# Two-layer hybrid network: S5, LRU, SSD and retention mixers with FFN

A Trainium2 kernel in Tile, and a series of changes to it. Each change is traced through the code, then its result is given.

Activations are kept as eight 128-partition tiles of 640 tokens, processed in halves of 320 columns. Each of the two layers runs a norm, four mixers written as generators and stepped in the order of `ORDER`, an output projection, a second norm and a gated FFN in four groups. The weights and activations of `col_tile` are split into a high and a low float32r part, and `mm3` sums three matmuls per product into PSUM banks. Pages of SBUF and banks of PSUM are handed out by tag; `Eng` adds a scheduling edge from the first write of each such page or bank to the previous first write of the same tag. All semaphores come from the tile framework, which follows reads and writes of each tile.

## The inputs

The reference program's inputs, by name, type and shape:

~~~text
x_prompt: float32 [1, 128, 1024]
x_sample: float32 [1, 512, 1024]
state_ssd: float32 [1, 2, 2, 4, 64, 64]
state_ret: float32 [1, 2, 2, 4, 64, 64]
state_s5: float32 [1, 2, 2, 16, 64, 2]
state_lru: float32 [1, 2, 2, 256]
c: float32 [1, 1024]
c_ctx: float32 [1024]
norm1_w: float32 [2, 1024]
norm2_w: float32 [2, 1024]
mod_w: float32 [2, 1024, 6144]
mod_b: float32 [2, 6144]
w_in: float32 [2, 1024, 2568]
ssd_conv_w: float32 [2, 4, 512]
ssd_conv_b: float32 [2, 512]
ssd_dt_bias: float32 [2, 2, 4]
ssd_a_log: float32 [2, 2, 4]
ssd_d: float32 [2, 4]
ssd_norm_w: float32 [2, 256]
ret_gn_w: float32 [2, 256]
s5_lam_re: float32 [2, 2, 16, 64]
s5_lam_im: float32 [2, 2, 16, 64]
s5_log_step: float32 [2, 2, 16]
s5_b_re: float32 [2, 16, 64, 16]
s5_b_im: float32 [2, 16, 64, 16]
s5_c_re: float32 [2, 16, 16, 64]
s5_c_im: float32 [2, 16, 16, 64]
s5_d: float32 [2, 256]
s5_glu_w: float32 [2, 256, 512]
lru_conv_w: float32 [2, 4, 256]
lru_conv_b: float32 [2, 256]
lru_wa: float32 [2, 2, 4, 64, 64]
lru_ba: float32 [2, 2, 4, 64]
lru_wx: float32 [2, 2, 4, 64, 64]
lru_bx: float32 [2, 2, 4, 64]
lru_lambda: float32 [2, 2, 256]
w_out: float32 [2, 1024, 1024]
ffn_w_up: float32 [2, 1024, 5632]
ffn_conv_w: float32 [2, 3, 2816]
ffn_conv_b: float32 [2, 2816]
ffn_w_down: float32 [2, 2816, 1024]
final_norm_w: float32 [1024]
~~~

## The kernel

This version passes the check below. Parts that the changes do not touch are left out, as marked.

~~~python
from contextlib import ExitStack
import numpy as np
import concourse.bass as bass
import concourse.tile as tile
from concourse import mybir
from concourse._compat import with_exitstack
F32 = mybir.dt.float32
F32R = mybir.dt.float32r
I32 = mybir.dt.int32
AF = mybir.ActivationFunctionType
ALU = mybir.AluOpType
PSUM = bass.MemoryType.PSUM
DRAM = bass.MemoryType.DRAM
P = 128
NT = 640
PGW = 648
P0, S0 = 2, 133
EPS = 1e-6
L = 2
HALF = ((0, 320), (320, 320))
SEG = (((0, 128, P0), (128, 192, S0)), ((0, 320, S0 + 192),))
CSEG = (((0, 128, 1), (128, 192, 0)), ((0, 320, 0),))
GRP = (6, 6, 6, 4)
NF = 22
TB = 161
RAWS, SPLITS = 4, 5
_PAR = [
# ... lines 28 to 31 left out
PAR = {}
# ... lines 33 to 36 left out
NPAR = _o
_CST = [
    ("idn", 128), ("ones", 128), ("triU", 128), ("triL", 128), ("cen", 128), ("j64", 128),
    ("rdec", 512), ("rrow", 512), ("rtail", 8), ("rcd", 4),
]
CST = {}
_o = 0
for _n, _w in _CST:
    CST[_n] = (_o, _w)
    _o += _w
NCST = _o
@with_exitstack
def hybrid_kernel(ctx: ExitStack, tc: tile.TileContext, I, O, dbg=None):
    nc = tc.nc
    fresh, last = {}, {}
    sec = ["start"]
    class Eng:
        def __init__(self, e):
            self.e = e
        def __getattr__(self, name):
            f = getattr(self.e, name)
            def call(*a, **k):
                r = f(*a, **k)
                if dbg is not None and hasattr(r, "ins"):
                    dbg[r.ins.name] = sec[0]
                out = a[0] if a else k.get("out", k.get("out_ap"))
                tag = fresh.pop(out.tensor.name, None)
                if tag is not None:
                    ins = r.ins
                    if tag in last:
                        tc.add_manual_dep(ins, last[tag], mybir.DependencyInfo(
                            mybir.DependencyClass.NoSync, mybir.DependencyReason.SCHED_ONLY), reason="tiles in order")
                    last[tag] = ins.name
                return r
            return call
    V, G, A, T, SP = Eng(nc.vector), Eng(nc.gpsimd), Eng(nc.scalar), Eng(nc.tensor), Eng(nc.sync)
    def pool(name, bufs=1, **kw):
        return ctx.enter_context(tc.tile_pool(name=name, bufs=bufs, **kw))
    cst = pool("cst")
    pgp = pool("pg")
    wp = pool("wp", 3)
    smp = pool("sm")
    chp = pool("ch", 2)
    psp = pool("ps", 1, space=PSUM)
    drm = pool("drm", space=DRAM)
    PAGES = {"A": 12, "B": 12, "C": 12, "Y": 8, "H": 16}
    BANKS = {"mm": 3, "a": 1, "b": 2, "c": 1, "mod": 1}
    def page(tag, dt=F32, name="pg"):
        t = pgp.tile([P, PGW], dt, tag=tag, name=name, bufs=PAGES[tag])
        fresh[t.tensor.name] = tag
        return t
    def paged(tag, shape, name, dt=F32):
        n = int(np.prod(shape))
        t = page(tag, dt, name)[:, :n]
        if len(shape) == 1:
            return t
        names = "abcd"[:len(shape)]
        return t.rearrange(f"p ({' '.join(names)}) -> p {' '.join(names)}", **dict(zip(names[1:], shape[1:])))
    def bank(tag):
        t = psp.tile([P, 512], F32, tag=tag, name=tag, bufs=BANKS[tag])
        fresh[t.tensor.name] = tag
        return t
    def r2f(ap):
        return ap.bitcast(F32)
    ct = cst.tile([P, NCST], F32, name="ct")
    SP.dma_start(ct, I["cst"])
    def C(name):
        o, w = CST[name]
        return ct[:, o:o + w]
    par = []
    for l in range(L):
        t = cst.tile([P, NPAR], F32, name=f"par{l}")
        SP.dma_start(t, I["par"][l])
        par.append(t)
    glob = cst.tile([P, 24], F32, name="glob")
    SP.dma_start(glob, I["glob"])
    c_eps = cst.tile([P, 1], F32, name="c_eps")
    V.memset(c_eps, EPS)
    c_tiny = cst.tile([P, 1], F32, name="c_tiny")
    V.memset(c_tiny, 1e-30)
    idn = C("idn")
    def pr(l, name, i=0, n=None):
        o, w = PAR[name]
        return par[l][:, o + i:o + (w if n is None else i + n)]
    x = [None] * 8
    xd = [drm.tile([8, P, NT], F32, name=f"xd{l}") for l in range(L)]
    def load_x(l):
        for k in range(8):
            x[k] = page("B", name="x")[:, :NT]
            SP.dma_start(x[k], I["x"][k] if l == 0 else xd[l][k])
    lo_eng = [G, V]
    lo_i = [0]
    def wsplit(ap, n, cut=512):
        out = []
        for c0 in range(0, n, cut):
            w = min(cut, n - c0)
            raw = wp.tile([P, 512], F32, tag="raw", name="raw", bufs=RAWS)
            SP.dma_start(raw[:, :w], ap[:, c0:c0 + w])
            hi = wp.tile([P, 512], F32R, tag="hi", name="hi", bufs=SPLITS)
            lo = wp.tile([P, 512], F32R, tag="lo", name="lo", bufs=SPLITS)
            A.copy(hi[:, :w], raw[:, :w])
            lo_i[0] += 1
            lo_eng[lo_i[0] % len(lo_eng)].tensor_tensor(lo[:, :w], raw[:, :w], r2f(hi[:, :w]), op=ALU.subtract)
            out.append((c0, c0 + w, hi, lo))
        return out
    def split(src, hi, lo, eng=None):
        A.copy(hi, src)
        (eng or G).tensor_tensor(lo, src, r2f(hi), op=ALU.subtract)
    def mm3(ps, wh, wl, mh, ml, first, last):
        T.matmul(ps, wh, mh, start=first, stop=False)
        T.matmul(ps, wh, ml, start=False, stop=False)
        T.matmul(ps, wl, mh, start=False, stop=last)
    def col_tile(w, act, nk=8, width=128, halves=(0, 1), col=None):
        col = col or (lambda k: k * width)
        old = sec[0]
        sec[0] = old + "*"
        out = [bank("mm") for _ in halves]
        for c0, c1, hi, lo in w:
            ks = [k for k in range(nk) if c0 <= col(k) < c1]
            for ps, h in zip(out, halves):
                o, n = HALF[h]
                for k in ks:
                    c = slice(col(k) - c0, col(k) - c0 + width)
                    mm3(ps[:width, :n], hi[:, c], lo[:, c], act[k][0][:, o:o + n], act[k][1][:, o:o + n],
                        k == 0, k == nk - 1)
        sec[0] = old
        return out
    def first_tiles(units, act):
        ws = [wsplit(u, 1024) for u in units]
        out = [[] for _ in ws]
        for h in range(2):
            for w, o in zip(ws, out):
                o += col_tile(w, act, halves=(h,))
        return out
    s4 = cst.tile([P, 8, 32], F32, name="s4")
    G.memset(s4, 0.0)
    A.activation(s4[:, :, 0:2], glob[:, 8:24].rearrange("p (k c) -> p k c", c=2), AF.Silu)
    modT = [[cst.tile([P, 8, 2], F32, name=f"mod{l}_{c}") for c in range(6)] for l in range(L)]
    def mod_units(l, c):
        ps = bank("mod")
        for k in range(8):
            for i in range(2):
                raw = wp.tile([P, 512], F32, tag="raw", name="raw", bufs=RAWS)
                SP.dma_start(raw, I["mod_w"][l, c, k, :, 512 * i:512 * i + 512])
                j = 2 * (k % 2) + i
                T.matmul(ps[32 * j:32 * j + 32, :], s4[:, k, :], raw, start=k < 2, stop=k > 5,
                         tile_position=(0, 32 * j))
            if k < 7:
                yield
        tt = smp.tile([P, 16, 32], F32, tag="modtt", name="modtt")
        V.transpose(tt, ps.rearrange("p (b r) -> p b r", r=32))
        tl = smp.tile([64, 16, 2], F32, tag="modtl", name="modtl")
# ... lines 189 to 195 left out
        V.tensor_tensor(dst, dst, pr(l, "mod_b", c * 8, 8).unsqueeze(2).to_broadcast([P, 8, 2]), op=ALU.add)
        yield
    fill = []
    def mod_queue(l, chunks):
        for c in chunks:
            fill.append(mod_units(l, c))
    def filler(n=1):
        old = sec[0]
        sec[0] = "mod"
        while n and fill:
            try:
                next(fill[0])
                n -= 1
            except StopIteration:
                fill.pop(0)
        sec[0] = old
    def drain():
        while fill:
            filler()
    amul = [[cst.tile([P, 8, 2], F32, name=f"am{l}_{i}") for i in range(2)] for l in range(L)]
    def mod_scale(l, i):
        nw = pr(l, "norm1" if i == 0 else "norm2")
        am = amul[l][i]
        V.scalar_tensor_tensor(am, modT[l][1 + 3 * i], 1.0,
                               nw.unsqueeze(2).to_broadcast([P, 8, 2]), op0=ALU.add, op1=ALU.mult)
        V.tensor_scalar(am, am, -0.5, None, op0=ALU.mult)
    def rsqrt_of(ms, q, p, out):
        A.activation(q, ms, AF.Abs_reciprocal_sqrt, bias=c_eps)
        V.scalar_tensor_tensor(p, ms, EPS, q, op0=ALU.add, op1=ALU.mult)
        V.tensor_tensor(p, p, q, op=ALU.mult)
        V.scalar_tensor_tensor(out, p, -3.0, q, op0=ALU.add, op1=ALU.mult)
    class Norm:
        def __init__(self):
            self.acc = page("Y", name="nacc")
            self.rs = page("Y", name="nrs")
        def add(self, k, h):
            o, n = HALF[h]
            acc = self.acc[:, o:o + n]
            if k == 0:
                A.activation(acc, x[k][:, o:o + n], AF.Square, scale=1.0 / 32.0)
                return
            sq = page("Y", name="nsq")[:, :n]
            A.activation(sq, x[k][:, o:o + n], AF.Square, scale=1.0 / 32.0)
            if k < 7:
                V.tensor_tensor(acc, acc, sq, op=ALU.add)
                return
            ps = bank("mod")[:, :n]
            T.matmul(ps, C("ones"), acc, start=True, stop=False)
            T.matmul(ps, C("ones"), sq, start=False, stop=True)
            rsqrt_of(ps, acc, sq, self.rs[:, o:o + n])
        def apply(self, l, i, h, hh):
            am, sh = amul[l][i], modT[l][3 * i]
            o, n = HALF[h]
            for k in range(8):
                t = chp.tile([P, 320], F32, tag="nt", name="nt")
                hi, lo = [v[:, o:o + n] for v in hh[k]]
                for a, w, c in CSEG[h]:
                    w = slice(a, a + w)
                    V.scalar_tensor_tensor(t[:, w], x[k][:, o:o + n][:, w], am[:, k, c:c + 1], self.rs[:, o:o + n][:, w],
                                           op0=ALU.mult, op1=ALU.mult)
                for a, w, c in CSEG[h]:
                    w = slice(a, a + w)
                    A.activation(hi[:, w], t[:, w], AF.Identity, bias=sh[:, k, c:c + 1])
                for a, w, c in CSEG[h]:
                    w = slice(a, a + w)
                    if k % 2:
                        A.activation(t[:, w], t[:, w], AF.Identity, bias=sh[:, k, c:c + 1])
                    else:
                        V.scalar_tensor_tensor(lo[:, w], t[:, w], sh[:, k, c:c + 1], r2f(hi[:, w]),
                                               op0=ALU.add, op1=ALU.subtract)
                if k % 2:
                    G.tensor_tensor(lo, t[:, :n], r2f(hi), op=ALU.subtract)
    def h_pages():
        return [(page("H", F32R, "hhi"), page("H", F32R, "hlo")) for _ in range(8)]
    def residual(m, h, ps, gate):
        o, n = HALF[h]
        for a, w, c in CSEG[h]:
            xs = x[m][:, o + a:o + a + w]
            V.scalar_tensor_tensor(xs, ps[:, a:a + w], gate[:, m, c:c + 1], xs, op0=ALU.mult, op1=ALU.add)
    def zero_pads(pg):
        G.memset(pg[:, 0:2], 0.0)
        G.memset(pg[:, 130:133], 0.0)
        G.memset(pg[:, 645:648], 0.0)
    EVP = 400
    def evac(pss, pg, rows=P):
        with tc.high_priority(EVP):
            for h in range(2):
                o, n = HALF[h]
                A.copy(pg[:rows, o:o + n], pss[h][:rows, :n])
    def evac_padded(pss, pg):
        zero_pads(pg)
        with tc.high_priority(EVP):
            for h in range(2):
                for a, w, d in SEG[h]:
                    A.copy(pg[:, d:d + w], pss[h][:, a:a + w])
    def conv(src, dst, w, b, left, ntap, act=True):
        n = 643
        for i in range(ntap):
            s = src[:, 2 + i - left:2 + i - left + n]
            d = dst[:, 2:2 + n]
            if i == 0 and act:
                A.activation(d, s, AF.Identity, scale=w[:, i:i + 1], bias=b)
            elif i == 0:
                V.tensor_scalar(d, s, w[:, i:i + 1], b, op0=ALU.mult, op1=ALU.add)
            else:
                V.scalar_tensor_tensor(d, s, w[:, i:i + 1], d, op0=ALU.mult, op1=ALU.add)
    cnt = [0]
    def sm(shape, dt=F32):
        cnt[0] += 1
        n = int(np.prod(shape))
        t = smp.tile([P, n], dt, tag=f"s16_{cnt[0] % 22}" if n <= 16 else f"s40_{cnt[0] % 12}", name="s")
        return t if len(shape) == 1 else t.rearrange("p (a b) -> p a b", b=shape[1])
    def s_tt(a, b, op, out=None):
        out = sm(a.shape[1:]) if out is None else out
        V.tensor_tensor(out, a, b, op=op)
        return out
    def s_ts(a, s0, op0, s1=None, op1=None, out=None, dt=F32):
        out = sm(a.shape[1:], dt) if out is None else out
        if op1 is None:
            V.tensor_scalar(out, a, s0, None, op0=op0)
        else:
            V.tensor_scalar(out, a, s0, s1, op0=op0, op1=op1)
        return out
    def s_stt(a, s, b, op0, op1, out=None):
        out = sm(a.shape[1:]) if out is None else out
        V.scalar_tensor_tensor(out, a, s, b, op0=op0, op1=op1)
        return out
    M_, A_, S_ = ALU.mult, ALU.add, ALU.subtract
    MAGIC = 12582912.0
    def s_exp(xin, out=None):
        xc = s_ts(xin, 88.0, ALU.min, -87.0, ALU.max)
        k = s_ts(xc, 1.4426950408889634, M_, MAGIC, A_)
        s_ts(k, MAGIC, S_, out=k)
        r = s_stt(k, -0.693359375, xc, M_, A_, out=xc)
        s_stt(k, 2.12194440e-4, r, M_, A_, out=r)
        p = s_ts(r, 1.0 / 5040.0, M_)
        for c in (1.0 / 720, 1.0 / 120, 1.0 / 24, 1.0 / 6, 0.5, 1.0):
            p = s_stt(p, c, r, A_, M_, out=p)
        p = s_ts(p, 1.0, A_, out=p)
        e = s_ts(k, 127.0, A_, 8388608.0, M_, dt=I32)
        return s_tt(p, e.bitcast(F32), M_, out=out)
    def s_log1p(t, out=None):
        d = s_ts(t, 2.0, A_)
        V.reciprocal(d, d)
        s = s_tt(t, d, M_, out=d)
        s2 = s_tt(s, s, M_)
        p = s_ts(s2, 1.0 / 17, M_)
        for c in (1.0 / 15, 1.0 / 13, 1.0 / 11, 1.0 / 9, 1.0 / 7, 1.0 / 5, 1.0 / 3):
            p = s_stt(p, c, s2, A_, M_, out=p)
        p = s_stt(p, 1.0, s, A_, M_, out=p)
        return s_ts(p, 2.0, M_, out=out)
    def s_softplus(xin, sign=1.0, out=None):
        y = s_ts(xin, sign, M_)
        na = s_stt(y, -1.0, y, M_, ALU.min)
        e = s_exp(na, out=na)
        lg = s_log1p(e)
        return s_stt(y, 0.0, lg, ALU.max, A_, out=out)
    def s_sincos(th):
# ... lines 354 to 380 left out
        return s_tt(co, sc, M_), s_tt(si, ss, M_)
    def s_cmul(a, b, out=None, conj=False):
        o = (sm(a[0].shape[1:]), sm(a[0].shape[1:])) if out is None else out
        t1 = s_tt(a[0], b[0], M_)
        t2 = s_tt(a[1], b[1], M_)
        t3 = s_tt(a[0], b[1], M_)
        t4 = s_tt(a[1], b[0], M_)
        s_tt(t1, t2, A_ if conj else S_, out=o[0])
        if conj:
            s_tt(t4, t3, S_, out=o[1])
        else:
            s_tt(t3, t4, A_, out=o[1])
        return o
    s5d = []
    for l in range(L):
        s5d.append((drm.tile([8, P, 512], F32, name=f"wb{l}"), drm.tile([8, P, 640], F32, name=f"wc{l}"),
                    drm.tile([8, P, 2, 2, TB], F32, name=f"tb{l}")))
    s5m4 = [cst.tile([P, 16], F32, name=f"s5m4_{l}") for l in range(L)]
    s5x0 = [cst.tile([P, 2, 16, 2], F32, name=f"s5x0_{l}") for l in range(L)]
    s5ph = [cst.tile([P, 2, 16], F32, name=f"s5ph_{l}") for l in range(L)]
    def s5_prep(l):
        wb, wc, tb = s5d[l]
        def keep(name, shape):
            return smp.tile([P] + shape, F32, tag=f"k_{name}", name=name)
# ... lines 405 to 506 left out
                def bc(t, n):
                    return t[:, o:o + 4].unsqueeze(2).to_broadcast([P, 4, n])
                def big(tag):
                    return paged("C", [4, 4, 32], tag)
# ... lines 511 to 518 left out
                def wide(t):
                    return t.unsqueeze(2).to_broadcast([P, 4, 4, 32])
                def pw(t):
                    return t[:, o:o + 4, :].unsqueeze(3).to_broadcast([P, 4, 4, 32])
# ... lines 523 to 574 left out
    def s5_mixer(l, hh, y):
# ... lines 576 to 596 left out
        fin = smp.tile([P, 2, 2, 8], F32, tag="s5fin", name="s5fin")
# ... lines 598 to 671 left out
        st = smp.tile([P, 2, 2, 8], F32, tag="s5st", name="s5st")
# ... lines 673 to 678 left out
        for i in range(2):
            for h in range(2):
                o, n = HALF[h]
                t = chp.tile([P, 320], F32, tag="nt", name="glut")
# ... lines 683 to 692 left out
    def lru_mixer(l, hh, y):
# ... lines 694 to 696 left out
        kk = smp.tile([P, 4], F32, tag="lkk", name="lkk")
        s_softplus(pr(l, "lam"), -1.0, out=kk)
        V.tensor_scalar(kk, kk, 2.0, None, op0=M_)
        k2 = smp.tile([P, 4], F32, tag="lk2", name="lk2")
        V.tensor_scalar(k2, kk, -2.0, None, op0=M_)
        hb = smp.tile([P, 8], F32, tag="lhb", name="lhb")
        V.tensor_scalar(hb[:, 0:4], pr(l, "lba"), 0.5, None, op0=M_)
        V.tensor_scalar(hb[:, 4:8], pr(l, "lbx"), 0.5, None, op0=M_)
        st = smp.tile([P, 2, 2], F32, tag="lst", name="lst")
        n = 644
        hs = []
        for i in range(2):
            yield
            pss = col_tile(wsplit(I["w_in"][l, i], 1024), hh)
            raw = page("A", name="lraw")
            evac_padded(pss, raw)
            xr = page("A", name="lxc")
            conv(raw, xr, pr(l, "lcw", 4 * i, 4), pr(l, "lcb", i, 1), 2, 4)
            G.memset(xr[:, 645:646], 0.0)
            for d in range(2):
                o = 2 * d + i
                gt = []
                for ax in range(2):
                    t = page("A", name="lg")
                    for h in range(2):
                        ps = bank("a")
                        T.matmul(ps[:, 0:322], gw[d][:, ax, i, :], xr[:, 2 + 322 * h:324 + 322 * h], start=True, stop=True)
                        A.activation(t[:, 2 + 322 * h:324 + 322 * h], ps[:, 0:322], AF.Tanh, scale=0.5,
                                     bias=hb[:, 4 * ax + o:4 * ax + o + 1])
# ... lines 726 to 736 left out
                hp = gt[1]
                ini = pr(l, "lri", o, 1)
                if d == 0:
                    G.tensor_copy(th[:, 130:131], ini)
                    V.tensor_tensor_scan(hp[:, 2:2 + n], tr, th, 0.0, op0=M_, op1=A_)
                    G.tensor_copy(st[:, d, i:i + 1], hp[:, 129:130])
                    h0 = hp
                else:
                    G.memset(tr[:, 643:644], 0.0)
                    G.tensor_copy(th[:, 643:644], ini)
                    V.tensor_tensor_scan(hp[:, 2:2 + n][:, ::-1], tr[:, ::-1], th[:, ::-1], 0.0, op0=M_, op1=A_)
                    G.tensor_copy(st[:, d, i:i + 1], hp[:, 2:3])
                    V.tensor_tensor(hp[:, 2:646], hp[:, 2:646], h0[:, 2:646], op=A_)
            hs.append(hp)
        SP.dma_start(O["st_lru"][l], st)
        yield
        for i in range(2):
            for a, w, s in ((0, 128, P0), (128, 512, S0)):
                G.tensor_tensor(y[i][:, a:a + w], y[i][:, a:a + w], hs[i][:, s:s + w], op=M_)
    def gates(l, hh, units, out, func):
        for i in range(2):
            yield
            pss = col_tile(wsplit(I["w_in"][l, units[i]], 1024), hh)
            for h in range(2):
                o, w = HALF[h]
                with tc.high_priority(EVP):
                    A.activation(out[i][:, o:o + w], pss[h][:, :w], func)
        yield
    def chunk_cols(k):
        return P0 if k == 0 else S0 + 128 * (k - 1)
    def halves_tile(tag, name):
        z = [paged(tag, [5, 128], name) for _ in range(2)]
        for g in range(2):
            G.memset(z[g][:, :, 64 - 64 * g:128 - 64 * g], 0.0)
        return z
    def tokens(src, cols, tag, put):
        for k0, n in ((0, 1), (1, 4)):
            ps = bank(tag)
            for k in range(n):
                c = cols(k0 + k)
                T.transpose(ps[:, 128 * k:128 * k + 128], src[:, c:c + 128], idn)
            put(ps[:, 0:128 * n].rearrange("p (k c) -> p k c", c=128), k0, n)
    def enter_states(tag, btag, src, t, lhs, rhs, cd, out):
        S = [paged(tag, [4, 128], "S") for _ in range(2)]
# ... lines 781 to 783 left out
        for d in range(2):
            ps = bank(btag)
            for j in range(4):
                k = 0 if j == 0 else j if d == 0 else 5 - j
                T.matmul(ps[:, 128 * j:128 * j + 128], lhs[:, k], rhs[d][:, k], start=True, stop=True)
            blk = [slice(64 * g, 64 * g + 64) for g in range(2)]
            for j in range(3):
# ... lines 791 to 798 left out
    def ssd_mixer(l, hh, y):
        dr = smp.tile([P, 8, 8], F32, tag="dtraw", name="dtraw")
        SP.dma_start(dr, I["w_dt"][l].rearrange("p (k c) -> p k c", c=8))
        dw = smp.tile([P, 8, 16], F32R, tag="dtw", name="dtw")
        V.tensor_copy(dw[:, :, 0:8], dr)
        V.tensor_tensor(dw[:, :, 8:16], dr, r2f(dw[:, :, 0:8]), op=S_)
        yield
        dtc = page("C", name="dtc")
        old = sec[0]
        sec[0] = old + "*"
        for o, n in HALF:
            ps = bank("mm")
# ... lines 811 to 813 left out
            A.copy(dtc[0:16, o:o + n], ps[:16, :n])
        sec[0] = old
        ps = bank("c")
        for t in range(5):
            T.transpose(ps[:, 16 * t:16 * t + 16], dtc[0:16, 128 * t:128 * t + 128], idn[0:16, 0:16])
        raw = sm([5, 8])
        pv = ps[:, :80].rearrange("p (a b) -> p a b", b=16)
        V.tensor_tensor(raw, pv[:, :, 0:8], pr(l, "dtb").unsqueeze(1).to_broadcast([P, 5, 8]), op=A_)
        V.tensor_tensor(raw, raw, pv[:, :, 8:16], op=A_)
        dt = smp.tile([P, 40], F32, tag="dt", name="dt")
        s_softplus(raw.rearrange("p a b -> p (a b)"), out=dt)
        dt3 = dt.rearrange("p (a b) -> p a b", b=8)
        na = s_exp(pr(l, "alog"))
        la = smp.tile([P, 5, 8], F32, tag="la", name="la")
        V.tensor_tensor(la, dt3, na.unsqueeze(1).to_broadcast([P, 5, 8]), op=M_)
        V.tensor_scalar(la, la, -1.0, None, op0=M_)
        ps = bank("c")
        T.matmul(ps[:, 0:40], C("triU"), la.rearrange("p a b -> p (a b)"), start=True, stop=True)
        T.matmul(ps[:, 40:80], C("triL"), la.rearrange("p a b -> p (a b)"), start=True, stop=True)
        T.matmul(ps[:, 80:120], C("ones"), la.rearrange("p a b -> p (a b)"), start=True, stop=True)
        cum = smp.tile([P, 5, 8], F32, tag="cum", name="cum")
        pv = ps[:, 0:120].rearrange("p (w a b) -> p w a b", w=3, b=8)
# ... lines 836 to 842 left out
        cd = smp.tile([P, 5, 2, 2], F32, tag="scd", name="scd")
# ... lines 844 to 846 left out
        tw = smp.tile([P, 2, 2, 2, 5], F32, tag="tw", name="tw")
# ... lines 848 to 850 left out
        def conv_tile(u, i):
            pss = col_tile(wsplit(I["w_in"][l, u], 1024), hh)
            rw = page("C", name="sraw")
            evac_padded(pss, rw)
            xc = page("C", name="sxc")
            conv(rw, xc, pr(l, "scw", 4 * i, 4), pr(l, "scb", i, 1), 2, 4)
            A.activation(xc[:, 2:645], xc[:, 2:645], AF.Silu)
            return xc
# ... lines 859 to 868 left out
        so = smp.tile([P, 2, 2, 64], F32, tag="sso", name="sso")
        for t in range(2):
# ... lines 871 to 873 left out
            def put(ps, k0, n):
                for g in range(2):
                    w = slice(64 * g, 64 * g + 64)
                    A.copy(xz[g][:, k0:k0 + n, w], ps[:, :, w])
# ... lines 878 to 884 left out
            S = enter_states("C", "c", I["st_ssd"][l], t, btok, xs, lambda d, k: cd[:, k, d, t:t + 1], so[:, :, t])
# ... lines 886 to 928 left out
        nw = smp.tile([P, 2], F32, tag="snw", name="snw")
# ... lines 930 to 933 left out
        for h in range(2):
# ... lines 935 to 939 left out
            p = chp.tile([P, 320], F32, tag="nt", name="srs")
# ... lines 941 to 944 left out
    def ret_mixer(l, hh, y):
# ... lines 946 to 949 left out
        so = smp.tile([P, 2, 2, 64], F32, tag="rso", name="rso")
# ... lines 951 to 953 left out
        def rotated(u):
            pss = col_tile(wsplit(I["w_in"][l, u], 1024), hh)
            q = page("A", name="rq")
            evac(pss, q)
            sw = page("A", name="rsw")
            V.stream_shuffle(sw[:, :512], q[:, 128:640], swap)
            V.tensor_tensor(sw[:, :512], sw[:, :512], sinp[:, :512], op=M_)
            G.tensor_tensor(q[:, 128:640], q[:, 128:640], cosp[:, :512], op=M_)
            V.tensor_tensor(q[:, 128:640], q[:, 128:640], sw[:, :512], op=A_)
            return q
        def attend(t, q, kx):
# ... lines 965 to 971 left out
            S = enter_states("A", "b", I["st_ret"][l], t, ktok, vs, lambda d, k: rcd[:, d, t:t + 1], so[:, :, t])
# ... lines 973 to 983 left out
            for ks in ((0, 1), (2, 3), (4,)):
                ps = bank("b")
                m = paged("A", [2, 256], "rM")
                for j, k in enumerate(ks):
                    cs = slice(128 * k, 128 * k + 128)
                    for g in range(2):
                        o = 256 * j + 128 * g
                        T.matmul(ps[:, o:o + 128], kx[:, cs], qz[g][:, cs], start=True, stop=True)
                    ms[k] = m[:, j]
                n = len(ks)
                V.tensor_tensor(m[:, 0:n], ps[:, 0:256 * n].rearrange("p (k c) -> p k c", c=256),
                                C("rdec")[:, 256 * t:256 * t + 256].unsqueeze(1).to_broadcast([P, n, 256]), op=M_)
            for k0, n in ((0, 1), (1, 4)):
                ps = bank("b")
                for k in range(k0, k0 + n):
                    out = ps[:, 128 * (k - k0):128 * (k - k0) + 128]
                    for g in range(2):
                        T.matmul(out, vz[t][g][:, k], ms[k][:, 128 * g:128 * g + 128], start=g == 0,
                                 stop=g == 1 and k == 0)
                    if k:
                        for d in range(2):
                            T.matmul(out, S[d][:, k - 1], qe[d][:, k - 1], start=False, stop=d == 1)
                A.copy(y[t][:, 128 * k0:128 * (k0 + n)], ps[:, 0:128 * n])
        yield
        q = rotated(12)
        yield
        kx = rotated(13)
        yield
        units = wsplit(I["w_in"][l, 14], 1024) + wsplit(I["w_in"][l, 15], 1024)
        vz = [halves_tile("B", "vz") for _ in range(2)]
        for c0 in (0, 2, 4):
            n = min(2, 5 - c0)
            ps = bank("b")
            old = sec[0]
            sec[0] = old + "*"
            for c in range(n):
                for k in range(8):
# ... lines 1021 to 1023 left out
                    o = ps[:, 256 * c:256 * c + 256]
                    T.matmul(o, mh, hi[:, w], start=k == 0, stop=False)
                    T.matmul(o, mh, lo[:, w], start=False, stop=False)
                    T.matmul(o, ml, hi[:, w], start=False, stop=k == 7)
            sec[0] = old
            for i in range(2):
                for g in range(2):
# ... lines 1031 to 1033 left out
        attend(0, q, kx)
        yield
        q = rotated(16)
        yield
        kx = rotated(17)
        gg = [page("A", name="rg") for _ in range(2)]
        gt = gates(l, hh, (18, 19), gg, AF.Silu)
        next(gt)
        for _ in range(2):
            yield
            next(gt)
        attend(1, q, kx)
        SP.dma_start(O["st_ret"][l], so)
        nw = smp.tile([P, 2], F32, tag="rnw", name="rnw")
        V.tensor_scalar(nw, pr(l, "gnw"), -0.5, None, op0=M_)
        for t in range(2):
            sq = page("A", name="rsq")
            for h in range(2):
                o, n = HALF[h]
                ps = bank("b")
                T.matmul(ps[:, :n], C("cen"), y[t][:, o:o + n], start=True, stop=True)
                A.copy(y[t][:, o:o + n], ps[:, :n])
                A.activation(sq[:, o:o + n], ps[:, :n], AF.Square)
                ps = bank("b")
                T.matmul(ps[:, :n], C("j64"), sq[:, o:o + n], start=True, stop=True)
                rs = chp.tile([P, 320], F32, tag="nt", name="rrs")
                p = chp.tile([P, 320], F32, tag="nt", name="rrp")
                rsqrt_of(ps[:, :n], sq[:, o:o + n], p, rs)
                V.scalar_tensor_tensor(rs, rs, nw[:, t:t + 1], y[t][:, o:o + n], op0=M_, op1=M_)
                V.tensor_tensor(y[t][:, o:o + n], rs, gg[t][:, o:o + n], op=M_)
    def step(name, g):
        old = sec[0]
        sec[0] = name
        more = next(g, 0) is None
        sec[0] = old
        return more
    ORDER = "s5 ssd lru ssd lru gb ssd gb lru z ssd z ssd ret ret ret ret ret ret ret".split()
    def layer(l, norm):
        sec[0] = f"norm{l}"
        hh = h_pages()
        for h in range(2):
            norm.apply(l, 0, h, hh)
        ys = {n: [page("Y", name="y" + n) for _ in range(2)] for n in ("s5", "lru", "ssd", "ret")}
        gens = {"s5": s5_mixer(l, hh, ys["s5"]), "lru": lru_mixer(l, hh, ys["lru"]), "ssd": ssd_mixer(l, hh, ys["ssd"]),
                "ret": ret_mixer(l, hh, ys["ret"]), "gb": gates(l, hh, (2, 3), ys["lru"], AF.Gelu_apprx_tanh),
                "z": gates(l, hh, (9, 11), ys["ssd"], AF.Silu)}
        for n in gens:
            if n != "ret":
                step(n + str(l), gens[n])
        for i, n in enumerate(ORDER):
            if n == "ret" and "ret" not in ORDER[:i]:
                step(n + str(l), gens[n])
            step(n + str(l), gens[n])
            if i == 0 and l == 0:
                load_x(0)
            if l == 0 and i >= 1:
                filler(2)
        for n in gens:
            assert not step(n + str(l), gens[n])
        drain()
        if l == 0:
            mod_scale(0, 1)
        else:
            load_x(l)
        sec[0] = f"wout{l}"
        def parts(n):
            r = []
            for t in ys[n]:
                h, lo = page("H", F32R, "yhi"), page("H", F32R, "ylo")
                split(t[:, :NT], h[:, :NT], lo[:, :NT], V)
                r.append((h, lo))
            return r
        act = parts("lru") + parts("s5") + parts("ssd")
        for m in range(8):
            pss = col_tile(wsplit(I["w_o1"][l, m], 768, 384), act, nk=6)
            for h in range(2):
                residual(m, h, pss[h], modT[l][2])
        act = parts("ret")
        us = wsplit(I["w_o2"][l, 0], 1024) + wsplit(I["w_o2"][l, 1], 1024)
        norm = Norm()
        h2 = h_pages()
        for h in range(2):
            for m in range(8):
                pss = col_tile([(0, 512) + us[m // 2][2:]], act, nk=2, halves=(h,),
                               col=lambda k: (m % 2) * 256 + k * 128)
                residual(m, h, pss[0], modT[l][2])
                norm.add(m, h)
            norm.apply(l, 1, h, h2)
        f = 0
        if l + 1 < L:
            mod_queue(l + 1, range(6))
        norm = Norm()
        for gi, gn in enumerate(GRP):
            aa = []
            sec[0] = f"up{l}"
            for k in range(gn):
                if f == 0:
                    gs = first_tiles([I["up"][l, 0], I["up"][l, 2]], h2)
                elif f > 1:
                    gs = [col_tile(wsplit(I["up"][l, 2 * f], 1024), h2)]
                filler()
                raw = page("Y", name="fraw")
                evac_padded(gs.pop(0), raw)
                c = page("Y", name="fc")
                conv(raw, c, pr(l, "fcw", 3 * f, 3), pr(l, "fcb", f, 1), 1, 3, False)
                A.activation(c[:, 2:645], c[:, 2:645], AF.Silu)
                pu = col_tile(wsplit(I["up"][l, 2 * f + 1], 1024), h2)
                filler()
                a = page("Y", name="fa")
                for h in range(2):
                    o, n = HALF[h]
                    for b, w, s in SEG[h]:
                        V.tensor_tensor(a[:, o + b:o + b + w], c[:, s:s + w], pu[h][:, b:b + w], op=M_)
                ah, al = page("A", F32R, "fah"), page("A", F32R, "fal")
                split(a[:, :NT], ah[:, :NT], al[:, :NT], V)
                aa.append((ah, al))
                f += 1
            last = gi == len(GRP) - 1
            sec[0] = f"down{l}"
            ws = {}
            n2 = 4 if gn == 4 else 2
            for m, hs in [(m, (0, 1)) for m in range(8 - n2)] + [(m, (h,)) for h in range(2) for m in range(8 - n2, 8)]:
                if m not in ws:
                    ws[m] = wsplit(I["dn"][gi][l, m], gn * 128, 512 if gn == 4 else 384)
                pss = col_tile(ws[m], aa, nk=gn, halves=hs)
                for h, ps in zip(hs, pss):
                    residual(m, h, ps, modT[l][5])
                    if last:
                        norm.add(m, h)
                filler()
                if last and l + 1 < L and hs[-1] == 1:
                    SP.dma_start(xd[l + 1][m], x[m])
        sec[0] = "prep"
        if l + 1 < L:
            s5_prep(l + 1)
            drain()
            mod_scale(l + 1, 0)
            mod_scale(l + 1, 1)
        return norm
    sec[0] = "init"
    load_x(0)
    norm = Norm()
# ... lines 1176 to 1181 left out
    mod_queue(0, range(2, 6))
    sec[0] = "prep"
    s5_prep(0)
    for l in range(L):
        norm = layer(l, norm)
    sec[0] = "fin"
    nw = smp.tile([P, 8], F32, tag="fnw", name="fnw")
    V.tensor_scalar(nw, glob[:, 0:8], -0.5, None, op0=M_)
    for h in range(2):
        o, n = HALF[h]
        for k in range(8):
            t = page("C", name="fin")[:, :n]
            V.scalar_tensor_tensor(t, x[k][:, o:o + n], nw[:, k:k + 1], norm.rs[:, o:o + n], op0=M_, op1=M_)
            SP.dma_start(O["y"][:, k, o:o + n], t)
_PERM = np.concatenate([np.arange(0, 64), np.arange(128, 192), np.arange(64, 128), np.arange(192, 256)])
def constants():
    c = np.zeros((P, NCST), np.float32)
    def put(name, v):
        o, w = CST[name]
        c[:, o:o + w] = np.asarray(v, np.float64).reshape(P, w)
# ... lines 1202 to 1244 left out
def layout(inp):
    n = {k: np.asarray(v) for k, v in inp.items()}
    D = {}
# ... lines 1248 to 1254 left out
    def cols(a):
        return np.swapaxes(a.reshape(a.shape[:-1] + (-1, P)), -1, -2)
    par = np.zeros((L, P, NPAR), np.float32)
    def put(name, v):
        o, w = PAR[name]
        par[:, :, o:o + w] = v.reshape(L, P, w)
# ... lines 1261 to 1272 left out
    def gn(a):
        return a.reshape(L, 2, 8, 2, 64).transpose(0, 3, 4, 1, 2).reshape(L, P, 16)
# ... lines 1275 to 1291 left out
    def unit(c):
        return w[..., c].transpose(0, 2, 1, 3).reshape(L, P, 1024)
    def halfk(c):
        return [w[:, 4 * u:4 * u + 4][..., c].transpose(0, 2, 1, 3).reshape(L, P, 1024) for u in range(2)]
    def tiles(base, perm=np.arange(256)):
        return [unit(base + perm[128 * i:128 * i + 128]) for i in range(len(perm) // 128)]
    r = 776
    lx, lg_ = tiles(2056), tiles(2312)
    us = lx + lg_ + tiles(1800)
    sx, sz = tiles(256, _PERM), tiles(0, _PERM)
    us += tiles(512, np.arange(256)) + [sx[0], sz[0], sx[1], sz[1]]
    rq, rk = tiles(r), tiles(r + 256)
    us += [rq[0], rk[0]] + halfk(r + 512 + np.arange(256)) + [rq[1], rk[1]] + tiles(r + 768)
    D["w_in"] = np.stack(us, axis=1)
    D["w_dt"] = w[..., 768:776].transpose(0, 2, 1, 3).reshape(L, P, 64)
# ... lines 1307 to 1312 left out
    f = 0
    for gi, k in enumerate(GRP):
        d = n["ffn_w_down"][:, 128 * f:128 * (f + k)].reshape(L, k, P, 8, P).transpose(0, 3, 2, 1, 4)
        D[f"dn{gi}"] = d.reshape(L, 8, P, 128 * k)
        f += k
    def blk32(re, im):
        o = np.zeros((L, 2, 64, 2, 8, 2, 16), np.float32)
        for i, a in enumerate((re, im)):
            a = a.reshape(L, 8, 2, 64, 16)
            for q in range(2):
                o[:, q, :, i, :, q, :] = a[:, :, q].transpose(0, 2, 1, 3)
        return o.reshape(L, P, 2, 8, 32)
# ... lines 1325 to 1337 left out
    def states(a, head):
        o = np.zeros((L, 2, 64, 2, 2, 2, 64), np.float32)
        for t in range(2):
            for q in range(2):
                o[:, q, :, :, t, q, :] = a[:, :, head(t, q)].transpose(0, 2, 1, 3)
        return o.reshape(L, P, 2, 2, 128)
# ... lines 1344 to 1346 left out
OUTS = {"y": (P, 8, NT), "st_ssd": (L, P, 2, 2, 64), "st_ret": (L, P, 2, 2, 64),
        "st_s5": (L, P, 2, 2, 8), "st_lru": (L, P, 2, 2)}
def unlayout(r):
    y = r["y"].transpose(2, 1, 0).reshape(NT, 1024)
    yp, ys = y[:128][None], y[128:][None]
    def states(a, head):
        a = a.reshape(L, 2, 64, 2, 2, 64)
        o = np.zeros((L, 2, 4, 64, 64), a.dtype)
        for t in range(2):
            for q in range(2):
                o[:, :, head(t, q)] = a[:, q, :, :, t].transpose(0, 2, 1, 3)
        return o[None]
    ssd = states(r["st_ssd"], lambda t, q: 2 * q + t)
    ret = states(r["st_ret"], lambda t, q: 2 * t + q)
    s5 = r["st_s5"].reshape(L, 2, 64, 2, 2, 8).transpose(0, 3, 5, 1, 2, 4).reshape(L, 2, 16, 64, 2)[None]
    lru = r["st_lru"].transpose(0, 2, 3, 1).reshape(L, 2, 256)[None]
    return tuple(np.ascontiguousarray(a) for a in (yp, ys, ssd, ret, s5, lru))
def kernel(**inputs):
    import concourse.bacc as bacc
    from concourse.bass_utils import run_bass_kernel_spmd
    nc = bacc.Bacc("TRN2", target_bir_lowering=False, num_devices=1)
    arrays, I, O = {}, {}, {}
    for name, a in layout(inputs).items():
        arrays[f"in_{name}"] = a
        I[name] = nc.dram_tensor(f"in_{name}", a.shape, mybir.dt.from_np(a.dtype), kind="ExternalInput").ap()
    I["dn"] = [I.pop(f"dn{g}") for g in range(len(GRP))]
    for name, s in OUTS.items():
        O[name] = nc.dram_tensor(f"out_{name}", s, F32, kind="ExternalOutput").ap()
    with tile.TileContext(nc) as tc:
        hybrid_kernel(tc, I, O)
    r = run_bass_kernel_spmd(nc, [arrays], core_ids=[0])
    return unlayout({name: r.results[0][f"out_{name}"] for name in OUTS})
~~~

## The check

Each version is built for the chip and then run in the instruction-level simulator with its race detector on. The run must end, and the outputs must be finite and agree with the reference within bounds. A version can fail by a data race (a PSUM bank conflict among them), a semaphore race, a deadlock, NaN or inf, wrong values, a read of memory that it has not written, or a refusal by the build. The simulator fills memory that was never written with NaN and refuses most reads of bytes that still belong to an earlier tile. Tile gives a tile its slot at its first write; tiles of one tag take their slots in the order in which the code first writes them, while other ready work may be reordered; a deadlock over slots is found when the kernel is built.

## Change 1, to the kernel above

~~~diff
--- before.py
+++ after.py
@@ -81,9 +81,10 @@
     drm = pool("drm", space=DRAM)
     PAGES = {"A": 12, "B": 12, "C": 12, "Y": 8, "H": 16}
     BANKS = {"mm": 3, "a": 1, "b": 2, "c": 1, "mod": 1}
-    def page(tag, dt=F32, name="pg"):
+    def page(tag, dt=F32, name="pg", fifo=True):
         t = pgp.tile([P, PGW], dt, tag=tag, name=name, bufs=PAGES[tag])
-        fresh[t.tensor.name] = tag
+        if fifo:
+            fresh[t.tensor.name] = tag
         return t
     def paged(tag, shape, name, dt=F32):
         n = int(np.prod(shape))
@@ -1073,7 +1074,7 @@
         hh = h_pages()
         for h in range(2):
             norm.apply(l, 0, h, hh)
-        ys = {n: [page("Y", name="y" + n) for _ in range(2)] for n in ("s5", "lru", "ssd", "ret")}
+        ys = {n: [page("Y", name="y" + n, fifo=False) for _ in range(2)] for n in ("lru", "ssd", "s5", "ret")}
         gens = {"s5": s5_mixer(l, hh, ys["s5"]), "lru": lru_mixer(l, hh, ys["lru"]), "ssd": ssd_mixer(l, hh, ys["ssd"]),
                 "ret": ret_mixer(l, hh, ys["ret"]), "gb": gates(l, hh, (2, 3), ys["lru"], AF.Gelu_apprx_tanh),
                 "z": gates(l, hh, (9, 11), ys["ssd"], AF.Silu)}
~~~

The change gives `page` a `fifo` flag, takes the eight `ys` tiles out of the chain that keeps first writes of one tag in order, and creates them in the order lru, ssd, s5, ret. Two things are to be checked: whether every `Y` tile can get a slot in whatever order the unchained `ys` tiles are first written, and whether the chain through `last` still orders the remaining `Y` tiles.

A layer writes eight `ys` pages, and `"Y": 8` gives eight slots. Before them come `nacc`, `nrs` and the `nsq` pages of `Norm`. `gates` fills the lru and ssd pages from `bank("mm")` tiles, and `attend` works on `q` and `kx`, which `rotated` takes from such tiles. Banks stay chained, so these follow the first `col_tile` of `lru_mixer`, whose second bank reads half 1 of `hh`, written after the last `nsq`. Even if the two s5 pages, whose mixer is given `hh`, came sooner, with `nacc`, `nrs` and the one `nsq` needed at a time that would make five of eight. After `norm.apply` the norm's pages are free, and all eight `ys` pages fit in any order. The next `nacc` squares an `x[0]` updated by both `residual` passes, hence after `parts` has split all eight.

`call` looks up `fresh.pop(out.tensor.name, None)`. A `ys` page was never entered, so it gets `None`, adds no edge and leaves `last["Y"]` alone. The next `nacc` is therefore linked to the preceding norm's last first write. Other callers keep `fifo=True`, and every edge points to an instruction written earlier, so no circle arises.

Verdict: it passes the check.

Result: the version passed the check.

## Change 2, to the kernel above

~~~diff
--- before.py
+++ after.py
@@ -79,7 +79,7 @@
     chp = pool("ch", 2)
     psp = pool("ps", 1, space=PSUM)
     drm = pool("drm", space=DRAM)
-    PAGES = {"A": 12, "B": 12, "C": 12, "Y": 8, "H": 16}
+    PAGES = {"A": 12, "B": 12, "C": 12, "Ya": 2, "Yb": 2, "Yc": 2, "Yd": 2, "H": 16}
     BANKS = {"mm": 3, "a": 1, "b": 2, "c": 1, "mod": 1}
     def page(tag, dt=F32, name="pg"):
         t = pgp.tile([P, PGW], dt, tag=tag, name=name, bufs=PAGES[tag])
@@ -226,15 +226,15 @@
         V.scalar_tensor_tensor(out, p, -3.0, q, op0=ALU.add, op1=ALU.mult)
     class Norm:
         def __init__(self):
-            self.acc = page("Y", name="nacc")
-            self.rs = page("Y", name="nrs")
+            self.acc = page("Ya", name="nacc")
+            self.rs = page("Ya", name="nrs")
         def add(self, k, h):
             o, n = HALF[h]
             acc = self.acc[:, o:o + n]
             if k == 0:
                 A.activation(acc, x[k][:, o:o + n], AF.Square, scale=1.0 / 32.0)
                 return
-            sq = page("Y", name="nsq")[:, :n]
+            sq = page("Yb", name="nsq")[:, :n]
             A.activation(sq, x[k][:, o:o + n], AF.Square, scale=1.0 / 32.0)
             if k < 7:
                 V.tensor_tensor(acc, acc, sq, op=ALU.add)
@@ -1073,7 +1073,8 @@
         hh = h_pages()
         for h in range(2):
             norm.apply(l, 0, h, hh)
-        ys = {n: [page("Y", name="y" + n) for _ in range(2)] for n in ("s5", "lru", "ssd", "ret")}
+        ys = {n: [page(tag, name="y" + n) for _ in range(2)]
+              for n, tag in (("lru", "Ya"), ("ssd", "Yb"), ("s5", "Yc"), ("ret", "Yd"))}
         gens = {"s5": s5_mixer(l, hh, ys["s5"]), "lru": lru_mixer(l, hh, ys["lru"]), "ssd": ssd_mixer(l, hh, ys["ssd"]),
                 "ret": ret_mixer(l, hh, ys["ret"]), "gb": gates(l, hh, (2, 3), ys["lru"], AF.Gelu_apprx_tanh),
                 "z": gates(l, hh, (9, 11), ys["ssd"], AF.Silu)}
@@ -1132,14 +1133,14 @@
                 elif f > 1:
                     gs = [col_tile(wsplit(I["up"][l, 2 * f], 1024), h2)]
                 filler()
-                raw = page("Y", name="fraw")
+                raw = page("Ya", name="fraw")
                 evac_padded(gs.pop(0), raw)
-                c = page("Y", name="fc")
+                c = page("Yb", name="fc")
                 conv(raw, c, pr(l, "fcw", 3 * f, 3), pr(l, "fcb", f, 1), 1, 3, False)
                 A.activation(c[:, 2:645], c[:, 2:645], AF.Silu)
                 pu = col_tile(wsplit(I["up"][l, 2 * f + 1], 1024), h2)
                 filler()
-                a = page("Y", name="fa")
+                a = page("Yc", name="fa")
                 for h in range(2):
                     o, n = HALF[h]
                     for b, w, s in SEG[h]:
@@ -1372,7 +1373,7 @@
     I["dn"] = [I.pop(f"dn{g}") for g in range(len(GRP))]
     for name, s in OUTS.items():
         O[name] = nc.dram_tensor(f"out_{name}", s, F32, kind="ExternalOutput").ap()
-    with tile.TileContext(nc) as tc:
+    with tile.TileContext(nc, schedule_with_timeline_sim=True) as tc:
         hybrid_kernel(tc, I, O)
     r = run_bass_kernel_spmd(nc, [arrays], core_ids=[0])
     return unlayout({name: r.results[0][f"out_{name}"] for name in OUTS})
~~~

The change splits the eight-slot tag `Y` into `Ya`, `Yb`, `Yc` and `Yd` with two slots each, and builds with `schedule_with_timeline_sim=True`. Two things are to be checked: whether `nacc`, `nrs`, `ylru` and `fraw` never need more than the two slots of `Ya` at once, and whether every wait for a slot or PSUM bank ends under the order that this scheduler picks.

On `Ya` the code writes `nacc` and `nrs`, two `ylru`, `nacc` and `nrs` again, 22 `fraw`, then the next norm's pair. `norm.apply(l, 0, h, hh)` reads `nrs` before `gates` is stepped, `parts("lru")` precedes `norm.add`, and `conv` reads each `fraw` before the next is created. The FFN's `Norm()` is built early, but its pages are first written in the last group, after all `fraw`. At most two are live. On `Yb` one `nsq`, two `yssd` or one `fc` are needed at a time, on `Yc` two `ys5` or one `fa`, and on `Yd` two `yret`.

Tiles of one tag take their slots in the order in which the code first writes them, so an early `zero_pads` memset cannot take one from an earlier page. `first_tiles` wants four `mm` banks of three. The fourth waits for the first, freed by the half-0 copies into `fraw`; that page needs only the slot `nacc` leaves after its second `rsqrt_of`. `h2` starts sixteen `H` pages while four from `parts("ret")` serve the half-1 `col_tile` matmuls, which touch no `h2` page. The second bank of the first `pu` waits for the multiply of the first one into `fa`, or for the copies into the next `fraw`. None of these waits needs the work that it holds up, so each ends whichever ready instruction is picked.

Verdict: it passes the check.

Result: the version passed the check.

## Change 3, to the kernel above

~~~diff
--- before.py
+++ after.py
@@ -749,7 +749,6 @@
                     V.tensor_tensor(hp[:, 2:646], hp[:, 2:646], h0[:, 2:646], op=A_)
             hs.append(hp)
         SP.dma_start(O["st_lru"][l], st)
-        yield
         for i in range(2):
             for a, w, s in ((0, 128, P0), (128, 512, S0)):
                 G.tensor_tensor(y[i][:, a:a + w], y[i][:, a:a + w], hs[i][:, s:s + w], op=M_)
@@ -1067,7 +1066,7 @@
         more = next(g, 0) is None
         sec[0] = old
         return more
-    ORDER = "s5 ssd lru ssd lru gb ssd gb lru z ssd z ssd ret ret ret ret ret ret ret".split()
+    ORDER = "s5 ssd lru ssd lru gb ssd ssd gb z ssd z ret ret ret ret ret ret ret".split()
     def layer(l, norm):
         sec[0] = f"norm{l}"
         hh = h_pages()
~~~

The change removes the `yield` before the closing multiply by `hs` in `lru_mixer` and rewrites `ORDER` with two `lru` steps and earlier `ssd` steps. Two things are to be checked: whether `gb` has written both `ys["lru"]` pages before `lru_mixer` multiplies them by `hs`, and whether each `ssd_mixer` step that reads a `ys["ssd"]` page follows the `z` step that writes it.

`gates` yields before each page, so the opening step of `gb` writes nothing; `ys["lru"][0]` is written at entry 6 of the new `ORDER` and `ys["lru"][1]` at entry 9. In `lru_mixer` the opening step stops at the first `yield` of the loop, entry 3 runs `i = 0`, and entry 5 runs `i = 1`. With the later `yield` gone, entry 5 falls through `SP.dma_start(O["st_lru"][l], st)` into the multiply. `G.tensor_tensor` then reads `y[0]` one entry before `gb` first writes it. Being also the first write, it takes a `Y` slot whose bytes still belong to an `nsq` page of `Norm.add`, and the simulator refuses the read. A chip would be harmed too: it would multiply stale bytes, and `gb` would then overwrite the product.

The fourth `ssd` step is now entry 8, ahead of the first `z` at 10, and the fifth is entry 11, ahead of the second `z` at 12. A read in those steps of a `ys["ssd"]` page that `z` has not yet written has the same fault, but both steps come after entry 5, where the lru multiply already reads an unwritten page.

Verdict: it reads memory that it has not written, or goes out of bounds.

Result: the version read memory that it had not written, or went out of bounds.

~~~text
RuntimeError: Attempt to read data for sbuf tensor ylru_1322 (id: 363) accessed memory that's potentially conflicting with
  - nsq_176 (line 85, id: 55)
~~~
